# A change to a kernel

A Trainium2 kernel in Tile. Each change is traced through the code before it is run; then its result is given, and at the end why.

## The inputs

From the reference program:

~~~python
D_MODEL = 1024
BATCH = 1
SEQ = 1024
DEPTH = 2
N_MIXERS = 2
N_MLSTM_LAYERS = (DEPTH + N_MIXERS - 1) // N_MIXERS
N_ATTN_LAYERS = DEPTH // N_MIXERS
MLSTM_HEADS = 4
MLSTM_QK_DIM = D_MODEL // (2 * MLSTM_HEADS)
MLSTM_V_DIM = D_MODEL // MLSTM_HEADS
MLSTM_CHUNK = 128
MLSTM_N_GATES = 4 * MLSTM_HEADS
MLSTM_IN_WIDTH = 2 * MLSTM_HEADS * MLSTM_QK_DIM + 2 * D_MODEL + MLSTM_N_GATES
FGATE_BIAS_LO = 3.0
FGATE_BIAS_HI = 6.0
ATTN_HEAD_DIM = 64
ATTN_Q_HEADS = D_MODEL // ATTN_HEAD_DIM
ATTN_KV_HEADS = 4
ATTN_GROUP = ATTN_Q_HEADS // ATTN_KV_HEADS
WINDOW = 128
ATTN_BLOCK = 128
ATTN_IN_WIDTH = (ATTN_Q_HEADS + 2 * ATTN_KV_HEADS) * ATTN_HEAD_DIM
ROPE_THETA = 10000.0
D_FF = -(-(8 * D_MODEL) // (3 * 256)) * 256
EPS = 1e-6
kernel_name = "bidir_mlstm_swa_hybrid_trunk"
_drawn_inputs = setup_inputs
def setup_inputs(seed: int = 0) -> dict:
    key = jax.random.key(seed)
    ks = jax.random.split(key, 16)
    f32 = jnp.float32
    def w(k, shape, fan_in):
        return jax.random.normal(k, shape, f32) * (fan_in ** -0.5)
    x = jax.random.normal(ks[0], (BATCH, SEQ, D_MODEL), f32)
    positions = jnp.broadcast_to(jnp.arange(SEQ, dtype=jnp.int32), (BATCH, SEQ))
    norm_mix_w = 1.0 + 0.02 * jax.random.normal(ks[1], (DEPTH, D_MODEL), f32)
    norm_ffn_w = 1.0 + 0.02 * jax.random.normal(ks[2], (DEPTH, D_MODEL), f32)
    norm_final_w = 1.0 + 0.02 * jax.random.normal(ks[3], (D_MODEL,), f32)
    mlstm_w_in = w(ks[4], (N_MLSTM_LAYERS, D_MODEL, MLSTM_IN_WIDTH), D_MODEL)
    fbias = jnp.linspace(FGATE_BIAS_LO, FGATE_BIAS_HI, MLSTM_HEADS, dtype=f32)
    base = jnp.stack([jnp.zeros_like(fbias), fbias, jnp.zeros_like(fbias), fbias], axis=0)
    mlstm_b_gate = (base[None] + 0.1 * jax.random.normal(ks[5], (N_MLSTM_LAYERS, 4, MLSTM_HEADS), f32)
                    ).reshape(N_MLSTM_LAYERS, MLSTM_N_GATES)
    mlstm_norm_w = 1.0 + 0.02 * jax.random.normal(ks[6], (N_MLSTM_LAYERS, D_MODEL), f32)
    mlstm_w_out = w(ks[7], (N_MLSTM_LAYERS, D_MODEL, D_MODEL), D_MODEL)
    attn_w_in = w(ks[8], (N_ATTN_LAYERS, D_MODEL, ATTN_IN_WIDTH), D_MODEL)
    attn_sink = 0.5 * jax.random.normal(ks[9], (N_ATTN_LAYERS, ATTN_Q_HEADS), f32)
    attn_w_out = w(ks[10], (N_ATTN_LAYERS, ATTN_Q_HEADS * ATTN_HEAD_DIM, D_MODEL), ATTN_Q_HEADS * ATTN_HEAD_DIM)
    ffn_w_in = w(ks[11], (DEPTH, D_MODEL, 2 * D_FF), D_MODEL)
    ffn_w_out = w(ks[12], (DEPTH, D_FF, D_MODEL), D_FF)
    return {"x": x, "positions": positions, "norm_mix_w": norm_mix_w, "norm_ffn_w": norm_ffn_w,
            "norm_final_w": norm_final_w, "mlstm_w_in": mlstm_w_in, "mlstm_b_gate": mlstm_b_gate,
            "mlstm_norm_w": mlstm_norm_w, "mlstm_w_out": mlstm_w_out, "attn_w_in": attn_w_in,
            "attn_sink": attn_sink, "attn_w_out": attn_w_out, "ffn_w_in": ffn_w_in,
            "ffn_w_out": ffn_w_out}
def setup_inputs(seed=0):
    import zlib
    import numpy as np
    out = dict(_drawn_inputs(seed))
    spreads = {}
    factors = {'norm_ffn_w': 2.905,
     'norm_final_w': 8.987,
     'mlstm_norm_w': 4.691,
     'attn_sink': 64.0,
     'attn_w_in': 2.725,
     'attn_w_out': 2.731}
    for name, (base, spread) in spreads.items():
        noise = np.random.default_rng([zlib.crc32(name.encode()), seed]).standard_normal(out[name].shape)
        drawn = base * np.exp(spread * noise) if base else spread * noise
        out[name] = __import__('jax').numpy.asarray(drawn.astype(out[name].dtype))
    for name, factor in factors.items():
        out[name] = (out[name] * factor).astype(out[name].dtype)
    return out
~~~

## The kernel

This version passes the check below. Parts that the changes do not touch are left out, as marked.

~~~python
import math
from contextlib import ExitStack, contextmanager
from fractions import Fraction
import numpy as np
import concourse.bass as bass
import concourse.tile as tile
from concourse import mybir
from concourse._compat import with_exitstack
from concourse.masks import make_identity
F32 = mybir.dt.float32
F32R = mybir.dt.float32r
I32 = mybir.dt.int32
AF = mybir.ActivationFunctionType
ALU = mybir.AluOpType
PSUM = bass.MemoryType.PSUM
DRAM = bass.MemoryType.DRAM
P = 128
S = 1024
D = 1024
KT = D // P
HALF = 512
NH = 4
DV = 256
VX = DV + 2
NC = 8
DFF = 2816
NF = DFF // P
EPS = 1e-6
NEG = -3.0e38
SLAB = 2 * S
N_SLABS = 21
FF_CHUNKS = ((0, 5), (5, 10), (10, 16), (16, 22))
NQ = 20
MAGIC = 12582912.0
TWO_PI = 6.283185307179586
def _pieces(n, bits):
    rest = Fraction("6.28318530717958647692528676655900576839433879875021164194988918461563281257")
    out = []
    for _ in range(n):
        step = Fraction(2) ** (math.floor(math.log2(float(rest))) - bits + 1)
        q = (rest / step).__floor__() * step
        out.append(float(q))
        rest -= q
    return out
def weave(main, fill=()):
    n = 0
    for i, m in enumerate(main):
        m()
        while n < len(fill) * (i + 1) // len(main):
            fill[n]()
            n += 1
def three(pairs):
    return [(l[a], r[b]) for a, b in ((0, 0), (0, 1), (1, 0)) for l, r in pairs]
class Trunk:
    def __init__(self, ctx, tc, h):
        self.tc, self.nc, self.h = tc, tc.nc, h
        self.n = 0
        pool = lambda name, bufs: ctx.enter_context(tc.tile_pool(name=name, bufs=bufs))
        self.const = pool("const", 1)
        self.wp = pool("wp", 2)
        self.sl = pool("sl", N_SLABS)
        dram = ctx.enter_context(tc.tile_pool(name="keep", bufs=1, space=DRAM))
        self.ykeep = [dram.tile([P, SLAB], F32, name=f"ykeep{i}") for i in range(6)]
        self.gkeep = dram.tile([4, NH, S], F32, name="gkeep")
        self.xkeep = dram.tile([P, KT, S], F32, name="xkeep")
        self.rkeep = dram.tile([4, 64, P], F32, name="rkeep")
        self.bounce = [dram.tile([4, 4, 32, S], F32, name=f"bounce{i}") for i in range(5)]
        self.pending = None
        self.cut_tiles = []
        self.tiles = self.feed(self.sources())
    def nm(self, s):
        self.n += 1
        return f"{s}_{self.n}"
    @contextmanager
    def phase(self, name, n_t2, banks):
        tc = self.tc
        with tc.tile_pool(name=name, bufs=2) as tmp:
            with tc.tile_pool(name=name + "p", bufs=2, space=PSUM) as ps:
                self.tmp, self.n_t2, self.ps, self.banks = tmp, n_t2, ps, banks
                yield
    def slab(self, dtype=F32):
        return self.sl.tile([P, SLAB], dtype, name=self.nm("slab"), tag="slab")
    def t(self, shape, dtype, tag, bufs):
        return self.tmp.tile(shape, dtype, name=self.nm(tag), tag=tag, bufs=bufs)
    def t2(self, dtype=F32):
        return self.t([P, HALF], dtype, "t2", self.n_t2)
    def bank(self, tag):
        return self.ps.tile([P, HALF], F32, name=self.nm(tag), tag=tag, bufs=self.banks[tag])
    def setup(self):
        nc, c = self.nc, self.const
        self.nw = c.tile([P, 6, KT], F32, name="nw")
        nc.sync.dma_start(self.nw, self.h["norms"])
        next(self.tiles)
        self.ident = c.tile([P, P], F32, name="ident")
        make_identity(nc, self.ident)
        self.ones_r = c.tile([P, P], F32R, name="ones")
        self.ones = self.ones_r.bitcast(F32)
        nc.vector.memset(self.ones, 1.0)
        self.mhalf = c.tile([P, NC], F32, name="mhalf")
        nc.vector.memset(self.mhalf, -0.5)
    def sources(self):
        h = self.h
        out = [(h["m_gate"], P)]
        out += [(h["m_in"][u], D) for u in range(3 * NH)]
        out += [(h["m_out"][u], D) for u in range(4)]
        ffn = [[], []]
        for i in range(2):
            for f0, f1 in FF_CHUNKS:
                ffn[i] += [(h["ffn_in"][i, f], D) for f in range(f0, f1)]
                ffn[i] += [(h["ffn_out"][i, dp, :, 2 * f0 * P:2 * f1 * P], (f1 - f0) * P) for dp in range(KT // 2)]
        att = [(h["a_in"][u], D) for u in range(6)] + [(h["a_out"][u], D) for u in range(4)]
        return out + ffn[0] + att + ffn[1]
    def feed(self, srcs):
        def load(i):
            raw = self.slab()
            self.nc.sync.dma_start(raw[:, :srcs[i][0].shape[-1]], srcs[i][0])
            return raw
        nxt = load(0)
        yield
        for i, (src, cols) in enumerate(srcs):
            raw, n = nxt, src.shape[-1]
            for o in range(0, n, cols):
                if o + cols == n and i + 1 < len(srcs):
                    nxt = load(i + 1)
                yield raw[:, o:o + cols], cols
    def cut(self, dst=None, fast=False):
        nc = self.nc
        r, n = next(self.tiles)
        if dst is None:
            hi = self.wp.tile([P, D], F32R, name=self.nm("wh"), tag="wh", bufs=2)
            lo = self.wp.tile([P, D], F32R, name=self.nm("wl"), tag="wl", bufs=2)
        else:
            hi, lo = dst[:, :n], dst[:, n:2 * n]
        m = n // 2 if fast else n
        for o in range(0, n, m):
            c = slice(o, o + m)
            nc.scalar.activation(hi[:, c], r[:, c], AF.Copy)
            (nc.vector if fast else nc.gpsimd).tensor_tensor(lo[:, c], r[:, c], hi[:, c].bitcast(F32), op=ALU.subtract)
        return hi, lo
    def w(self, fast=False):
        return self.cut_tiles.pop() if self.cut_tiles else self.cut(fast=fast)
    def ahead(self):
        if not self.cut_tiles:
            self.cut_tiles.append(self.cut())
    def split(self, hi, lo, src, eng=None):
        self.nc.scalar.activation(hi, src, AF.Copy)
        (eng or self.nc.vector).tensor_tensor(lo, src, hi.bitcast(F32), op=ALU.subtract)
    def split_scaled(self, hi, lo, src, scale):
        self.nc.scalar.activation(hi, src, AF.Copy, scale=scale)
        self.nc.vector.scalar_tensor_tensor(
            lo, src, scale, hi.bitcast(F32), op0=ALU.mult, op1=ALU.subtract
        )
    def mm3(self, out, pairs, start=True, stop=True):
        jobs = three(pairs)
        for i, (l, r) in enumerate(jobs):
            self.nc.tensor.matmul(
                out, lhsT=l, rhs=r,
                start=start and i == 0, stop=stop and i == len(jobs) - 1,
            )
    def product(self, pairs, done, n, rows=P, cols=HALF, bank="mm"):
        st = {}
        def part(i):
            if i == 0:
                p = pairs()
                st["ps"] = self.bank(bank)[:rows, :cols]
                st["jobs"] = three(p[:-1]) + three(p[-1:])
            jobs = st["jobs"]
            for j in range(len(jobs) * i // n, len(jobs) * (i + 1) // n):
                l, r = jobs[j]
                self.nc.tensor.matmul(st["ps"], lhsT=l, rhs=r, start=j == 0, stop=j == len(jobs) - 1)
            if i == n - 1:
                done(st["ps"])
        return [lambda i=i: part(i) for i in range(n)]
    def load_x(self, src):
        self.x = [self.slab() for _ in range(4)]
        for half in range(2):
            o = slice(half * HALF, (half + 1) * HALF)
            for j in range(4):
                self.nc.sync.dma_start(
                    self.x[j].rearrange("p (k t) -> p k t", k=2)[:, :, o], src[:, 2 * j:2 * j + 2, o]
                )
    def xv(self, d, half):
        o = (d % 2) * S + half * HALF
        return self.x[d // 2][:, o:o + HALF]
    def xt(self, d, t, n):
        o = (d % 2) * S + t
        return self.x[d // 2][:, o:o + n]
    def norm_begin(self, which, final=False):
        self.which = which
        self.seen = [0, 0]
        self.final = final
        self.R = self.const.tile([P, S], F32, name=self.nm("R"), tag="R", bufs=1)
        self.rcol = self.const.tile([P, NC], F32, name=self.nm("rcol"), tag="rcol", bufs=1)
        if not final:
            self.hn = [[self.slab(F32R) for _ in range(4)] for _ in range(2)]
    def hnv(self, k, half):
        o = (k % 2) * S + half * HALF
        return self.hn[0][k // 2][:, o:o + HALF], self.hn[1][k // 2][:, o:o + HALF]
    def norm_split(self, d, half):
        self.split_scaled(*self.hnv(d, half), self.xv(d, half), self.nw[:, self.which, d:d + 1])
    def norm_square(self, d, half):
        nc = self.nc
        x, acc = self.xv(d, half), self.Rv(half)
        n = self.seen[half]
        self.seen[half] += 1
        if n == 0:
            nc.scalar.activation(acc, x, AF.Square)
            return
        sq = self.t2()
        nc.scalar.activation(sq, x, AF.Square)
        eng = nc.vector if n == KT - 1 else nc.gpsimd
        eng.tensor_tensor(acc, acc, sq, op=ALU.add)
    def norm_direct(self, half):
        nc = self.nc
        V, G = nc.vector, nc.gpsimd
        a, b = (self.slab() for _ in range(2))
        for d in range(KT):
            x = self.xv(d, half)
            sq = (b if d % 2 else a)[:, d // 2 * HALF:(d // 2 + 1) * HALF]
            if half and d < 6:
                nc.scalar.activation(sq, x, AF.Square)
            else:
                G.tensor_tensor(sq, x, x, op=ALU.mult)
        V.tensor_tensor(a[:, :S], a[:, :S], b[:, :S], op=ALU.add)
        G.tensor_tensor(a[:, S:], a[:, S:], b[:, S:], op=ALU.add)
        yield
        V.tensor_tensor(a[:, :S], a[:, :S], a[:, S:], op=ALU.add)
        V.tensor_tensor(self.Rv(half), a[:, :HALF], a[:, HALF:S], op=ALU.add)
        yield
    def norm_add(self, d, half):
        self.norm_split(d, half)
        self.norm_square(d, half)
    def rsqrt(self, out, ss, n, tag, w):
        nc = self.nc
        v = self.t([P, w], F32, tag + "v", 2)
        g = self.t([P, w], F32, tag + "g", 2)
        nc.vector.tensor_scalar(v, ss, 1.0 / n, EPS, op0=ALU.mult, op1=ALU.add)
        nc.gpsimd.tensor_tensor(out, v, self.mhalf[:, :w], op=ALU.pow)
        for _ in range(2):
            nc.vector.scalar_tensor_tensor(g, out, -0.5, out, op0=ALU.mult, op1=ALU.mult)
            nc.vector.tensor_tensor(g, g, v, op=ALU.mult)
            nc.vector.scalar_tensor_tensor(out, g, 1.5, out, op0=ALU.add, op1=ALU.mult)
    def norm_sums(self, half):
        nc = self.nc
        pss = self.bank("mx")
        acc = self.Rv(half)
        for j in range(4):
            nc.tensor.matmul(
                pss[:, j:j + 1], lhsT=acc[:, j * P:(j + 1) * P], rhs=self.ones[:, 0:1], start=True, stop=True
            )
        self.rsqrt(self.rcol[:, half * 4:half * 4 + 4], pss[:, 0:4], D, "n", 4)
# ... lines 252 to 266 left out
    def norm_rows(self, half):
        self.spread(half * HALF, HALF)
# ... lines 269 to 282 left out
    def last_sums(self, t, n):
        nc = self.nc
        pss = self.bank("mx")
        m, c = n // P, t // P
        for j in range(m):
            o = slice(t + j * P, t + (j + 1) * P)
            nc.tensor.matmul(pss[:, j:j + 1], lhsT=self.R[:, o], rhs=self.ones[:, 0:1], start=True, stop=False)
            nc.tensor.matmul(
                pss[:, j:j + 1], lhsT=self.sq[:, j * P:(j + 1) * P], rhs=self.ones[:, 0:1], start=False, stop=True
            )
        self.rsqrt(self.rcol[:, c:c + m], pss[:, :m], D, "n", m)
    def last_out(self, t, n):
# ... lines 295 to 305 left out
        R = self.R[:, t:t + n]
# ... lines 307 to 312 left out
    def norm_end(self):
        sums = lambda: [self.norm_sums(half) for half in range(2)]
        rows = lambda: [self.norm_rows(half) for half in range(2)]
        self.pending = [sums, rows]
    def settle(self):
        if self.pending:
            self.pending.pop(0)()
    def Rv(self, half):
        return self.R[:, half * HALF:(half + 1) * HALF]
    def dense_pairs(self, w, half, m=P):
        hi, lo = w
        return [((hi[:, k * m:(k + 1) * m], lo[:, k * m:(k + 1) * m]), self.hnv(k, half)) for k in range(KT)]
    def dense(self, w, half, m=P, bank="mm"):
        box = []
        for f in self.product(lambda: self.dense_pairs(w, half, m), box.append, 1, rows=m, bank=bank):
            f()
        return box[0]
    def v_parts(self, done):
        st = {}
        def part(c, j, n, i):
# ... lines 333 to 342 left out
            jobs = three(pairs)
            for a in range(len(jobs) * i // n, len(jobs) * (i + 1) // n):
                l, r = jobs[a]
                self.nc.tensor.matmul(
                    st[c], lhsT=l, rhs=r, start=j == 0 and a == 0, stop=j == 1 and a == len(jobs) - 1
                )
            if j == 1 and i == n - 1:
# ... lines 350 to 352 left out
    def ffn(self, i, which, final=False, between=None, spill=None):
        nc = self.nc
        def gate(f, half, pg, pu, ht):
            s = self.t2()
            nc.vector.tensor_tensor(s, pg, self.Rv(half), op=ALU.mult)
            nc.scalar.activation(s, s, AF.Silu)
            nc.gpsimd.tensor_tensor(s, s, self.Rv(half), op=ALU.mult)
            nc.vector.tensor_tensor(s, s, pu, op=ALU.mult)
            o = half * HALF
            self.split(ht[:, o:o + HALF], ht[:, S + o:S + o + HALF], s)
        for ci, (f0, f1) in enumerate(FF_CHUNKS):
            last = ci == len(FF_CHUNKS) - 1
            nk = f1 - f0
            hs = []
# ... lines 367 to 399 left out
                def tokens(d, t, n):
                    po = self.bank("mm")[:, :n]
                    w = ws[d]
                    self.mm3(po, [
                        (
                            (w[0][:, k * P:(k + 1) * P], w[1][:, k * P:(k + 1) * P]),
                            (hs[k][:, t:t + n], hs[k][:, S + t:S + t + n]),
                        )
                        for k in range(nk)
                    ])
                    self.last_add(d, t, n, po)
# ... lines 411 to 452 left out
            def done(po):
                x = self.xv(d, half)
                nc.vector.tensor_tensor(x, x, po, op=ALU.add)
                if last:
                    self.norm_add(d, half)
            return self.product(pairs, done, 6)
        return sum((piece(d, half) for d in range(KT) for half in range(2)), [])
    def take_back(self, kept, y):
        raw = self.slab()
        self.nc.sync.dma_start(raw, kept)
        def part(half, j):
            if j == 0:
                y.append(self.slab(F32R))
            t, o = y[half], j * HALF
            self.split(
                t[:, o:o + HALF], t[:, S + o:S + o + HALF],
                raw[:, j * S + half * HALF:j * S + (half + 1) * HALF], self.nc.vector if j else self.nc.gpsimd,
            )
        return [lambda half=half, j=j: part(half, j) for half in range(2) for j in range(2)]
    def gates(self):
        nc, h, c = self.nc, self.h, self.rows_pool
        V, A, T = nc.vector, nc.scalar, nc.tensor
        w = self.w()
        bg = c.tile([16, 1], F32, name="bg")
        A.dma_start(bg, h["bgate"])
        rows = self.rows_pool.tile([P, SLAB], F32R, name="rows")
        nc.gpsimd.memset(rows.bitcast(F32), 0.0)
        E = self.t2()[:, :P]
# ... lines 481 to 486 left out
        self.sel = c.tile([P, P], F32R, name="sel")
        V.tensor_copy(self.sel, E)
        gr = self.slab()
        Q = 64
# ... lines 491 to 506 left out
        yield
        V.scalar_tensor_tensor(a, F, -1.0, F, op0=ALU.mult, op1=ALU.max)
        A.activation(e, a, AF.Exp, scale=-1.0)
        V.tensor_scalar(a, e, 2.0, None, op0=ALU.add)
# ... lines 511 to 519 left out
        def scan(out, d0, d1, op0, op1):
            V.tensor_tensor_scan(out[0:32], d0[0:32], d1[0:32], NEG if op1 == ALU.max else 0.0, op0=op0, op1=op1)
            V.tensor_tensor_scan(
                out[32:Q][:, ::-1], d0[32:Q][:, ::-1], d1[32:Q][:, ::-1],
                NEG if op1 == ALU.max else 0.0, op0=op0, op1=op1,
            )
        scan(b, self.ones[:Q], F, ALU.mult, ALU.add)
        u = tl[:Q, 10 * P:13 * P].rearrange("p (j l) -> p j l", l=P)
        V.tensor_tensor(u[:, 0], I, b, op=ALU.subtract)
        cm = z
        scan(cm, self.ones[:Q], u[:, 0], ALU.mult, ALU.max)
        sm = c.tile([Q, 6], F32, name="msmall")
        bl, cl, am, mp, ml, nml = (sm[:, j:j + 1] for j in range(6))
# ... lines 533 to 543 left out
        for k in range(2 * NH):
            f = slice(k * NC, (k + 1) * NC)
            d0, d1, o = (row[:, j * Q:(j + 1) * Q][:, f] for j in range(3))
            if k >= NH:
                d0, d1, o = d0[:, ::-1], d1[:, ::-1], o[:, ::-1]
            V.tensor_tensor_scan(o, d0, d1, 0.0, op0=ALU.add, op1=ALU.max)
        r3 = lambda j: row[:, j * Q:(j + 1) * Q].rearrange("p (k c) -> p k c", c=NC)
        V.tensor_copy(r3(3)[:, :NH, 1:NC], r3(2)[:, :NH, 0:NC - 1])
# ... lines 552 to 555 left out
        V.tensor_copy(mp, pm[:Q, 0:1])
        V.tensor_tensor(ml, mp, cl, op=ALU.max)
        V.tensor_scalar(nml, ml, -1.0, None, op0=ALU.mult)
        V.tensor_scalar(M, cm, mp, None, op0=ALU.max)
        rw = self.slab(F32R)[:Q, :4 * P].rearrange("p (j l) -> p j l", l=P)
        A.activation(rw[:, 0], M, AF.Copy, scale=-1.0)
# ... lines 562 to 580 left out
        self.col = c.tile([P, 3, Q], F32, name="col")
# ... lines 582 to 587 left out
        self.sp = c.tile([P, Q], F32, name="sp")
        V.tensor_copy(self.sp, pd[:, :Q])
    def cidx(self, c, d, hh):
        return 32 * d + hh * NC + c
    def m_in(self, hh, t):
        nc, h = self.nc, self.h
        V, A = nc.vector, nc.scalar
# ... lines 595 to 597 left out
            def pairs():
                if w == 0 and half == 0:
                    t["qk" if unit == 0 else "so"] = self.slab()
                if half == 0:
                    st["w"] = self.w()
                else:
                    self.ahead()
                return self.dense_pairs(st["w"], half)
            def done(ps):
                if unit == 0 and w == 0:
                    V.scalar_tensor_tensor(
                        dst(), ps, 128.0 ** -0.5, self.Rv(half), op0=ALU.mult, op1=ALU.mult
                    )
                else:
                    V.tensor_tensor(dst(), ps, self.Rv(half), op=ALU.mult)
                if unit:
                    A.activation(dst(), dst(), AF.Sigmoid)
            return self.product(pairs, done, 8)
        def value(c, ps):
            if c == 0:
                vx = t["vx"] = [
                    self.sl.tile([P, NC, VX], F32R, name=self.nm("vx"), tag="slab") for _ in range(2)
                ]
                for i, val in ((0, 1.0), (1, 0.0)):
                    V.memset(vx[i][:, :, DV:DV + 1].bitcast(F32), val)
                    V.memset(vx[i][:, :, DV + 1:VX].bitcast(F32), 0.0)
            vx = t["vx"]
            self.split_scaled(vx[0][:, c, :DV], vx[1][:, c, :DV], ps, self.rcol[:, c:c + 1])
        fs = sum((feature(u, w, half) for u in range(2) for w in range(2) for half in range(2)), [])
        return fs, self.v_parts(value)
    def m_mix(self, hh, st, keep):
        nc = self.nc
        V, A, G, T = nc.vector, nc.scalar, nc.gpsimd, nc.tensor
# ... lines 631 to 695 left out
        def part(t, d, cc):
            o = d * HALF + cc * P
            return t[:, o:o + P], t[:, S + o:S + o + P]
# ... lines 699 to 717 left out
        def step(s, d):
# ... lines 719 to 729 left out
            V.scalar_tensor_tensor(
                dn, pn[:, DV:DV + 1], -1.0, self.col[:, 2, self.cidx(c, d, hh):self.cidx(c, d, hh) + 1], op0=ALU.mult, op1=ALU.max
            )
            V.tensor_tensor(dn, dn, pn[:, DV:DV + 1], op=ALU.max)
            V.reciprocal(dn, dn)
            if s < 4:
# ... lines 736 to 742 left out
        def scale():
            st["rs"] = self.t([P, NC], F32, "rs", 2)
            self.rsqrt(st["rs"], st["ss"], DV, "m", NC)
# ... lines 746 to 779 left out
    def mlstm(self):
        nc, h = self.nc, self.h
        with ExitStack() as es:
            self.rows_pool = es.enter_context(self.tc.tile_pool(name="rows", bufs=1))
# ... lines 784 to 829 left out
    def rope_tables(self):
        nc = self.nc
        V, A = nc.vector, nc.scalar
# ... lines 833 to 837 left out
        invf = self.const.tile([P, 1], F32, name="invf")
# ... lines 839 to 857 left out
        lim = 3.1415925
        V.tensor_scalar(kl, r, lim, -lim, op0=ALU.min, op1=ALU.max)
        A.activation(self.sin, kl, AF.Sin)
        V.tensor_scalar(r1, r, 1.5707963267948966, None, op0=ALU.add)
        V.tensor_scalar(kh, r1, 3.141592653589793, -TWO_PI, op0=ALU.is_gt, op1=ALU.mult)
        V.tensor_tensor(r1, r1, kh, op=ALU.add)
        V.tensor_scalar(r1, r1, lim, -lim, op0=ALU.min, op1=ALU.max)
        A.activation(self.cos, r1, AF.Sin)
    def rope_in(self, u, scale, pre=None):
        nc = self.nc
        V, G = nc.vector, nc.gpsimd
        st = {"late": []}
        def first(half, p1):
            t = st[half] = self.slab()
            a, b, c, d = (t[:, j * HALF:(j + 1) * HALF] for j in range(4))
            o = half * HALF
            V.tensor_tensor(a, p1, self.cos[:, o:o + HALF], op=ALU.mult)
            V.tensor_tensor(d, p1, self.sin[:, o:o + HALF], op=ALU.mult)
        def second(half, p2):
            t = st[half]
            a, b, c, d = (t[:, j * HALF:(j + 1) * HALF] for j in range(4))
            o = half * HALF
            V.tensor_tensor(b, p2, self.sin[:, o:o + HALF], op=ALU.mult)
            V.tensor_tensor(c, p2, self.cos[:, o:o + HALF], op=ALU.mult)
            G.tensor_tensor(a, a, b, op=ALU.subtract)
            G.tensor_tensor(c, c, d, op=ALU.add)
            sp = self.slab(F32R)
            for j, src in ((0, a), (1, c)):
                hi, lo = (sp[:, (j + i) * HALF:(j + i + 1) * HALF] for i in (0, 2))
                if scale is None:
                    self.split(hi, lo, src)
                else:
                    self.split_scaled(hi, lo, src, scale)
            for q in range(4):
                nc.sync.dma_start(
                    self.bounce[u][:, q, :, o:o + HALF],
                    sp[:, q * HALF:(q + 1) * HALF].bitcast(F32),
                )
        def dense(w, half):
            def pairs():
                if half == 0:
                    st["w"] = self.w()
                else:
                    self.ahead()
                if pre and w == 0 and half == 1:
                    self.settle()
                if pre and w == 1 and half == 0:
                    self.settle()
                    pre()
                    for i, p in enumerate(st["late"]):
                        first(i, p)
                return self.dense_pairs(st["w"], half)
            def done(ps):
                if w:
                    second(half, ps)
                elif pre:
                    st["late"].append(ps)
                else:
                    first(half, ps)
            return self.product(pairs, done, 12)
        return sum((dense(w, half) for w in range(2) for half in range(2)), [])
    def load_q(self, g):
        self.qst[g] = [self.slab(F32R) for _ in range(2)]
        for i, t in enumerate(self.qst[g]):
            self.nc.sync.dma_start(
                t.bitcast(F32).rearrange("p (h s) -> p h s", h=2),
                self.bounce[1 + g][2 * i:2 * i + 2].rearrange("h q r s -> (q r) h s"),
            )
    def load_k(self, g):
        t = self.ks[g] = self.slab(F32R)
        for i in range(2):
            self.nc.sync.dma_start(
                t[64 * i:64 * i + 64].bitcast(F32).rearrange("p (a s) -> p a s", a=2),
                self.bounce[0][g].rearrange("(a j) r s -> (j r) a s", a=2),
            )
    def attn_values(self):
        def value(c, ps):
            if c == 0:
                self.vt = [
                    self.slab(F32R).rearrange("p (c g a e) -> p c g a e", c=NC, g=2, a=2) for _ in range(2)
                ]
            for j in range(2):
                src = ps[:, j * P:(j + 1) * P].rearrange("p (g e) -> p g e", g=2)
                v = self.vt[j]
                self.split_scaled(v[:, c, :, 0], v[:, c, :, 1], src, self.rcol[:, c:c + 1])
        return self.v_parts(value)
    @staticmethod
    def band(b):
        k0, k1 = max(b - 1, 0), min(b + 2, NC)
        return k0, k1 - k0
    def attn_soft(self, g, b, st):
        nc = self.nc
        V, A, G, T = nc.vector, nc.scalar, nc.gpsimd, nc.tensor
        k0, nk = self.band(b)
        n = nk * P
        m0 = (k0 - (b - 1)) * P
        def head(hd):
            if hd == 0:
                st["e"] = self.t([P, 4, 3 * P], F32, "e", 3)
                st["m"] = [self.t([P, 4], F32, "sm" + x, 3) for x in "mde"]
            e, (mx, dn, ek) = st["e"], st["m"]
            qst, kk = self.qst[g], self.ks[g]
            ps = self.bank("sc")
            lq = qst[hd // 2][:, (hd % 2) * S + b * P:(hd % 2) * S + (b + 1) * P]
            for j in range(2):
                T.matmul(
                    ps[:, :n], lhsT=lq, rhs=kk[:, j * S + k0 * P:j * S + (k0 + nk) * P],
                    start=j == 0, stop=j == 1,
                )
            c, s = slice(hd, hd + 1), slice(4 * g + hd, 4 * g + hd + 1)
            V.tensor_tensor_reduce(
                out=e[:, hd, :n], in0=ps[:, :n], in1=self.mask[:, m0:m0 + n], scale=1.0, scalar=self.nsink[:, s],
                op0=ALU.add, op1=ALU.min, accum_out=mx[:, c],
            )
            A.activation(e[:, hd, :n], e[:, hd, :n], AF.Exp, bias=mx[:, c], scale=-1.0, accum_out=dn[:, c])
            A.activation(ek[:, c], mx[:, c], AF.Exp, bias=self.sink[:, s])
        def scale(j):
            e, (mx, dn, ek) = st["e"], st["m"]
            d = dn[:, j:j + 2]
            V.tensor_tensor(d, d, ek[:, j:j + 2], op=ALU.add)
            V.reciprocal(d, d)
            G.tensor_tensor(
                e[:, j:j + 2, :n], e[:, j:j + 2, :n], d.unsqueeze(2).broadcast_to([P, 2, n]), op=ALU.mult,
            )
        return [lambda hd=hd: head(hd) for hd in range(4)], [lambda j=j: scale(j) for j in (0, 2)]
    def attn_tr(self, g, b, st):
        k0, nk = self.band(b)
        def block(t):
            pt = self.bank("tp")
            for i, hd in enumerate((0, 2, 1, 3)):
                self.nc.tensor.transpose(pt[:, i * P:(i + 1) * P], st["e"][:, hd, t * P:(t + 1) * P], self.ident)
            hi, lo = self.t2(F32R), self.t2(F32R)
            self.split(hi, lo, pt)
            st.setdefault("p", []).append((hi, lo))
        return [lambda t=t: block(t) for t in range(nk)]
    def attn_pv(self, g, b, st):
        nc = self.nc
        V, A, G = nc.vector, nc.scalar, nc.gpsimd
        pts = st["p"]
        vt = self.vt[g // 2][:, :, g % 2].rearrange("p c a e -> p c (a e)")
        k0, nk = self.band(b)
        po = self.bank("mx")
        for i in range(2 * nk):
            nc.tensor.matmul(
                po, lhsT=vt[:, k0 + i % nk, :], rhs=pts[i % nk][i // nk], start=i == 0, stop=i == 2 * nk - 1
            )
        t = self.R[:64, :HALF]
        A.activation(t, po[64:128], AF.Copy)
        o = self.R[:, HALF + b % 2 * 256:HALF + b % 2 * 256 + 256]
        for par in range(2):
            V.tensor_tensor(
                o[par * 64:par * 64 + 64], po[0:64, par * 256:par * 256 + 256], t[:, par * 256:par * 256 + 256],
                op=ALU.add,
            )
        o2 = o.rearrange("p (j t) -> p j t", j=2)
        if g < 2:
            keep = self.ykeep[3 + g].rearrange("p (j t) -> p j t", j=2)
            nc.sync.dma_start(keep[:, :, b * P:(b + 1) * P], o2)
        else:
            c = (b % 4) * P
            if c == 0:
                self.y23[g - 2].append(self.slab(F32R))
            yy = self.y23[g - 2][b // 4].rearrange("p (a j t) -> p a j t", a=2, j=2)
            self.split(yy[:, 0, :, c:c + P], yy[:, 1, :, c:c + P], o2, G)
    def attn_setup(self):
        nc = self.nc
        V, G = nc.vector, nc.gpsimd
        mask = self.mask = self.const.tile([P, 3 * P], F32, name="mask")
        G.memset(mask, 0.0)
        G.affine_select(
            out=mask[:, 0:P], in_=mask[:, 0:P], pattern=[[1, P]], compare_op=ALU.is_ge,
            fill=-NEG, base=0, channel_multiplier=-1,
        )
        G.affine_select(
            out=mask[:, 2 * P:], in_=mask[:, 2 * P:], pattern=[[-1, P]], compare_op=ALU.is_ge,
            fill=-NEG, base=0, channel_multiplier=1,
        )
        self.sink = self.const.tile([P, 16], F32, name="sink")
        nc.sync.dma_start(self.sink, self.h["sink"])
        self.nsink = self.const.tile([P, 16], F32, name="nsink")
        V.tensor_scalar(self.nsink, self.sink, -1.0, None, op0=ALU.mult)
    def attn(self):
        nc = self.nc
        def tables():
            for half in range(2):
                for tab in (self.cos, self.sin):
                    tb = tab[:, half * HALF:(half + 1) * HALF]
                    (nc.gpsimd if half else nc.vector).tensor_tensor(tb, tb, self.Rv(half), op=ALU.mult)
        with self.phase("a", 6, dict(mm=3, sc=2, tp=2, mx=1)):
            self.qst, self.ks, self.y23 = {}, {}, [[], []]
            weave(self.rope_in(1, -0.125, tables))
            weave(self.rope_in(0, None))
            values = self.attn_values()
            values[4:4] = [lambda: self.load_q(0)]
            values[12:12] = [lambda: self.load_k(0)]
            weave(values)
            units = [(g, b) for g in range(4) for b in range(NC)]
            n = len(units)
            st = [{} for _ in units]
            qs = sum((self.rope_in(1 + g, -0.125) for g in range(1, 4)), [])
            y01 = [[], []]
            outs = self.out_pair(y01)
            nq = no = 0
            backs = [None, None]
            for i in range(n + 3):
                so, sc = self.attn_soft(*units[i], st[i]) if i < n else ([], [])
                tr = self.attn_tr(*units[i - 2], st[i - 2]) if 2 <= i <= n + 1 else []
                pv = [lambda: self.attn_pv(*units[i - 3], st[i - 3])] if i >= 3 else []
                main = [pv, tr[:1], so[:1], tr[1:2], so[1:2], tr[2:], so[2:3] + sc[:1], so[3:], sc[1:]]
                main = [m for m in main if m]
                if i % NC == 6 and i < n - NC:
                    g = i // NC + 1
                    main[-1] += [lambda: self.load_q(g), lambda: self.load_k(g)]
                for j in range(2):
                    if i == NQ + (-1, -1)[j]:
                        backs[j] = self.take_back(self.ykeep[3 + j], y01[j])
                    if i == NQ + (-1, -1)[j] + 1:
                        for k, f in enumerate(backs[j]):
                            main[2 * k + j].append(f)
                if i == NQ:
                    self.load_x(self.xkeep)
                if i < NQ + 0:
                    k = len(qs) * (i + 1) // (NQ + 0)
                    fill, nq = qs[nq:k], k
                else:
                    k = max(0, len(outs) * (i - NQ - 0) // (n + 2 - NQ - 0))
                    fill, no = outs[no:k], k
                weave([lambda m=m: [f() for f in m] for m in main], fill)
            self.norm_begin(3)
            weave(self.out_pair(self.y23, True))
            self.norm_end()
    def dump(self):
        for j in range(4):
            self.nc.sync.dma_start(
                self.h["out"][:, 2 * j:2 * j + 2, :], self.x[j].rearrange("p (k t) -> p k t", k=2)
            )
    def run(self, stop=None):
        self.setup()
        self.mlstm()
        if stop == 1:
            return self.dump()
        with self.phase("f0", 10, dict(mm=6, mx=2)):
            self.attn_setup()
            self.ffn(0, 2, between=self.rope_tables, spill=self.xkeep)
        if stop == 2:
            return self.dump()
        self.attn()
        if stop == 3:
            return self.dump()
        with self.phase("f1", 10, dict(mm=6, mx=2)):
            self.ffn(1, 4, final=True)
@with_exitstack
def trunk(ctx: ExitStack, tc: tile.TileContext, h, stop=None):
    Trunk(ctx, tc, h).run(stop)
def _pack(w):
    k, n = w.shape[0] // P, w.shape[1]
    return w.reshape(k, P, n).transpose(1, 0, 2).reshape(P, k * n)
def _two(a, b):
    return np.concatenate([_pack(a), _pack(b)], axis=1)
def _pack_out(wo):
    w = wo.reshape(2, 4, P, 2, 4, P).transpose(0, 3, 2, 4, 1, 5)
    return np.ascontiguousarray(w).reshape(4, P, 2 * D)
def arrange(inp):
    g = lambda n: np.asarray(inp[n])
    out = {}
    out["x"] = np.ascontiguousarray(g("x")[0].T.reshape(KT, P, S).transpose(1, 0, 2))
    out["pos"] = np.ascontiguousarray(g("positions").reshape(1, S))
    j = np.arange(P) % 32
    out["invf"] = (np.float64(10000.0) ** (-j / 32.0)).astype(np.float32).reshape(P, 1)
    col = lambda v: v.reshape(KT, P).T
    nm, nf = g("norm_mix_w"), g("norm_ffn_w")
    out["norms"] = np.ascontiguousarray(np.stack(
        [col(nm[0]), col(nf[0]), col(nm[1]), col(nf[1]), col(g("norm_final_w")), col(g("mlstm_norm_w")[0])],
        axis=1,
    ))
    w = g("mlstm_w_in")[0]
    gw = w[:, 3072:].reshape(D, 4, 4)
    bg = g("mlstm_b_gate")[0].reshape(4, 4)
    kinds = [0, 2, 1, 3]
    out["bgate"] = np.ascontiguousarray(bg[kinds].reshape(16, 1))
    out["m_gate"] = _pack(np.ascontiguousarray(gw[:, kinds].reshape(D, 16)))
    units = []
    for hh in range(NH):
        units.append(_two(w[:, hh * P:(hh + 1) * P], w[:, 512 + hh * P:512 + (hh + 1) * P]))
        o = 2048 + hh * DV
        units.append(_two(w[:, o:o + P], w[:, o + P:o + DV]))
        wv = w[:, 1024 + hh * DV:1024 + (hh + 1) * DV]
        units.append(_two(wv[:512], wv[512:]))
    out["m_in"] = np.stack(units)
    out["m_out"] = _pack_out(g("mlstm_w_out")[0])
    w = g("attn_w_in")[0]
    wq = w[:, :1024].reshape(D, 16, 2, 32)
    wk = w[:, 1024:1280].reshape(D, 4, 2, 32)
    wv = w[:, 1280:]
    ab = lambda t: _two(*(np.ascontiguousarray(t[:, :, i]).reshape(D, P) for i in range(2)))
    qs = [ab(wq[:, 4 * q:4 * q + 4]) for q in range(4)]
    units = [qs[0], ab(wk), _two(wv[:512], wv[512:])] + qs[1:]
    out["a_in"] = np.stack(units)
    out["a_out"] = _pack_out(g("attn_w_out")[0])
    out["sink"] = np.ascontiguousarray(np.broadcast_to(g("attn_sink"), (P, 16)))
    fi, fo = g("ffn_w_in"), g("ffn_w_out")
    out["ffn_in"] = np.ascontiguousarray(
        fi.reshape(2, KT, P, 2, NF, P).transpose(0, 4, 2, 3, 1, 5)
    ).reshape(2, NF, P, 2 * D)
    fo = fo.reshape(2, NF, P, KT // 2, 2, P).transpose(0, 3, 2, 4, 1, 5)
    out["ffn_out"] = np.ascontiguousarray(np.concatenate(
        [fo[:, :, :, :, a:b].reshape(2, KT // 2, P, 2 * (b - a) * P) for a, b in FF_CHUNKS], axis=-1
    ))
    return out
def kernel(**inputs):
    import concourse.bacc as bacc
    from concourse.bass_utils import run_bass_kernel_spmd
    nc = bacc.Bacc("TRN2", target_bir_lowering=False, num_devices=1, dynamic_dma_scratch_size=1024)
    arrays, h = {}, {}
    for name, a in arrange(inputs).items():
        arrays[f"in_{name}_dram"] = a
        h[name] = nc.dram_tensor(
            f"in_{name}_dram", a.shape, mybir.dt.from_np(a.dtype), kind="ExternalInput"
        ).ap()
    h["out"] = nc.dram_tensor("out_0_dram", (P, KT, S), F32, kind="ExternalOutput").ap()
    with tile.TileContext(nc) as tc:
        trunk(tc, h)
    r = run_bass_kernel_spmd(nc, [arrays], core_ids=[0])
    o = r.results[0]["out_0_dram"]
    return np.ascontiguousarray(o.transpose(1, 0, 2).reshape(D, S).T).reshape(1, S, D)
~~~

## The check

Each version is built for the chip and then run in the instruction-level simulator with its race detector on. The run must end, and the outputs must be finite and agree with the reference within bounds. A version can fail by a data race, a semaphore race, a deadlock, NaN or inf, wrong values, a read of memory that it has not written, or a refusal by the build. The simulator fills memory that was never written with NaN and refuses most reads of bytes that still belong to an earlier tile. Tile gives a tile its slot at its first write; tiles of one tag take their slots in the order in which the code first writes them, while other ready work may be reordered; a deadlock over slots is found when the kernel is built.

## Change 1, to the kernel above

~~~diff
--- before.py
+++ after.py
@@ -30,7 +30,7 @@
 SLAB = 2 * S
 N_SLABS = 21
 FF_CHUNKS = ((0, 5), (5, 10), (10, 16), (16, 22))
-NQ = 20
+NQ = 19
 MAGIC = 12582912.0
 TWO_PI = 6.283185307179586
 def _pieces(n, bits):
@@ -1076,11 +1076,11 @@
                             main[2 * k + j].append(f)
                 if i == NQ:
                     self.load_x(self.xkeep)
-                if i < NQ + 0:
-                    k = len(qs) * (i + 1) // (NQ + 0)
+                if i < NQ + 1:
+                    k = len(qs) * (i + 1) // (NQ + 1)
                     fill, nq = qs[nq:k], k
                 else:
-                    k = max(0, len(outs) * (i - NQ - 0) // (n + 2 - NQ - 0))
+                    k = max(0, len(outs) * (i - NQ - 1) // (n + 2 - NQ - 1))
                     fill, no = outs[no:k], k
                 weave([lambda m=m: [f() for f in m] for m in main], fill)
             self.norm_begin(3)
~~~

### Trace

1. The diff, hunk by hunk.
   - Hunk 1: `NQ` goes from 20 to 19. It sets the trips of `take_back` and `load_x`, so it moves "slab" tag slots and reads of `ykeep[3]`, `ykeep[4]` and `xkeep`.
   - Hunk 2: the fill expressions trade `NQ + 0` for `NQ + 1` and `NQ - 0` for `NQ - 1`, touching the order of `qs` and `outs`.

2. Fill arithmetic. Old: `i < 20`, divisor 20. New: `i < 19 + 1`, divisor 20. For outs, old is `(i - 20) // (34 - 20)` with n = 32, and new is `(i - 19 - 1)` over `32 + 2 - 19 - 1` = 14. Both give the same slices: trip 0 emits qs[0:7] of 3*48 = 144, trip 18 ends at 136, trip 19 ends at 144, and outs take their first pieces at trip 21. The fill is unchanged.

3. What does move: `if i == NQ + (-1, -1)[j]` fires at trip 18 instead of 19, the parts join `main` at trip 19 instead of 20, and `load_x(self.xkeep)` runs at trip 19 instead of 20.

4. Index check on `main[2 * k + j].append(f)`, with k up to 3 and j up to 1, hence index 7. At trip 19, tr serves unit 17 = (2,1), whose band has 3 blocks, so all nine entries of `main` are non-empty. Index 7 exists.

5. Slots at trip 19, against N_SLABS = 21. Is `hn` still live when `load_x` asks for four slabs? Yes: `dense_pairs` reads `hnv` until qs piece 143, at the end of trip 19. Live at that point: hn 8, the cos/sin table 1, vt 2, q/k of group 2 3, the feed's raw 1 (after `ahead` took the first tile of `a_out[0]`), two raws of `take_back`, and rope slab for half 1 1. That is 18, and x makes 22 even once the half-0 rope slab and its `sp` drain, so the last x slab must wait for an hn slab.

6. Can that become a cycle? The next first writes are `y23[0]` (pv of unit 16) and the `y01` slabs, and these must wait. The eight hn slabs are released by qs matmuls 136 to 143. Those matmuls use an "mm" bank opened in trip 18 and weights already cut, so they need none of the waiting slabs. Other ready work may be reordered past the blocked splits. The printed lines show no cycle.

7. `load_x` source: `xkeep` is named as `spill` of the first ffn, two phases earlier. Its store lines are left out, but the move by one trip inside `attn` does not cross them. The new x slabs are not read by qs, which reads `hn`, so this move is harmless.

8. `take_back` source. `raw = self.slab()` and `self.nc.sync.dma_start(raw, kept)` run when `take_back` is called, not inside the returned lambdas. The call sits in the trip body before `weave`. Which writes of `ykeep[3 + g]` come before it at trip 18? `pv` calls `attn_pv(*units[i - 3], ...)`, and unit u is group u // 8, block u % 8.
   - Group 0: units 0 to 7, written at trips 3 to 10. `ykeep[3]` is complete.
   - Group 1: units 8 to 15, written at trips 11 to 18. Block 7 is unit 15, and its pv runs inside trip 18's `weave`.

9. So at trip 18 the load of `ykeep[4]` is issued in code order before `nc.sync.dma_start(keep[:, :, b * P:(b + 1) * P], o2)` with b = 7. Might Tile's dependency tracking put the store first? It follows the traced order: the load comes first and the store becomes a write after a read. The semaphores preserve that order, so this is not a race. With the old NQ the load came at trip 19, after unit 15's store.

10. What do those bytes hold? Tokens 896 to 1023 for both j, so 128 partitions by 256 fp32 of the DRAM tile. Among the printed lines the only writer of `ykeep[4]` is `attn_pv` with g = 1. Whether mlstm stored into index 4 lies in left-out lines. On the printed lines the columns were never written. `raw` thus carries unwritten bytes, and the trip 19 splits take them into `y01[1]`, then into the out projection for tokens 896 to 1023.

11. Weighing. The early load is certain on every schedule, since trace order fixes it. The slot squeeze in steps 5 and 6 is only a possible concern, although a deadlock would show at build. The forecast is a read of the never-written last block of `ykeep[4]`. It could instead be reported as NaN, or as stale finite values if unseen lines filled that tile earlier.

Verdict before the run: it reads memory that it has not written, or goes out of bounds (chance of passing: 3 in 100).

### Result

The version produced NaN or inf.

~~~text
NonfiniteError: ykeep4_70 has 32768 nan elements, 12.5%
~~~

## Trying a fix

Steps 8 to 10 found it: `ykeep4_70` is `ykeep[4]`, and its 32768 NaN elements, 128 × 256 or 12.5% of 128 × 2048, are unit 15's unstored block. Only `j = 1` needs a later load, so `NQ = 19` and the early `load_x` can stay.

~~~diff
--- before.py
+++ after.py
@@ -1070,7 +1070,7 @@
                     main[-1] += [lambda: self.load_q(g), lambda: self.load_k(g)]
                 for j in range(2):
-                    if i == NQ + (-1, -1)[j]:
+                    if i == NQ + (-1, 0)[j]:
                         backs[j] = self.take_back(self.ykeep[3 + j], y01[j])
-                    if i == NQ + (-1, -1)[j] + 1:
+                    if i == NQ + (-1, 0)[j] + 1:
                         for k, f in enumerate(backs[j]):
                             main[2 * k + j].append(f)
~~~

The `ykeep[4]` load moves to trip 19, after unit 15's store in trip 18; its splits move to trip 20, before the first `outs` pieces at trip 21. The main risk is slab order: the second raw now comes just before the four x slabs. It waits only for that store, and with 18 + 4 slabs against 21 the last x slab waits for an hn slab, which the qs pieces of trip 19 release. The failing version built with earlier demands, so a deadlock is unlikely. Chance of passing: 92 in 100.

The patched version passed the check.

The pass bears out loading `ykeep[4]` at trip 19, and no slot deadlock arose; the patched version was not run on a chip. The patch cures the fault, giving up the earlier trip for `j = 1` alone. Calling `take_back` for `j = 1` at the end of trip 18's `main` would be another place, which was not run. "It waits only for that store" is false: the whole-tile load also needs group 1's seven earlier stores and a slab slot.

## Why change 1 failed

A dependency follows trace order: a load traced before a store can only make the store wait. The old `NQ = 20` protected these lines, since it kept the call for j = 1 a trip behind group 1's last store. A chip would be harmed (not run): the load would take whatever DRAM held for tokens 896 to 1023.

The trace in hindsight. The forecast was right about the fault, though the run reported it as NaN, which step 11 allowed for. Steps 8 to 10 decided it.

Step 5 is false in "`dense_pairs` reads `hnv` until qs piece 143": for that product it only forms the views, at piece 132, and the matmuls read them until piece 143. Step 6 is false in "qs matmuls 136 to 143": these are pieces, and with 24 jobs over 12 parts each holds two matmuls, 16 in all. Step 7 is false in "two phases earlier": the spill is in phase `f0`, directly before `attn`, so one phase.

The failing run settles step 10's doubt about left-out mlstm stores: the block's columns were still NaN. That version was built and reached the simulator, so the deadlock that step 11 left open did not appear; `load_x` at trip 19 is also in the patched version.

To carry over. When a software-pipeline constant moves a load by a trip, find the trip of the last store whose bytes the load must read, and check that the load comes after it in code order; for that, see whether the load is issued at the call or inside a deferred lambda.
